# Two-block transformer: forgetting attention, gated feed-forward, delta-rule and differential attention

A Trainium2 kernel in raw Bass, and a series of changes to it. Each change is traced through the code, then its result is given.

The sync engine streams 136 weight units in pairs through the four-slot ring `RAW`, and the Pool engine splits each unit into a float32r high part `HI` and a remainder `LO`. The PE multiplies both parts with the split activations `GH` and `GL` as three products per tile, while the Vector engine evacuates PSUM with the RMS factor `RB` and the Scalar engine does squares, roots, exponentials, Silu and copies. A first mixer, a feed-forward and a second mixer (delta-rule scan plus differential attention) follow one another and reuse one SBUF arena through overlapping placements. The order between engines, and much of the order within one, is written by hand as counted semaphores: `w_landed`, `hi_made`, `unit_split` and `unit_done` run the weight ring, and the later stages have counts of their own.

## The inputs

The reference program's inputs, by name, type and shape:

~~~text
x: float32 [1, 512, 1024]
norm_mix_g: float32 [1, 1024]
w_in: float32 [1, 1024, 2568]
f_bias: float32 [1, 8]
sg_ln_g: float32 [1, 8, 64]
sg_w: float32 [1, 8, 128, 128]
sg_b: float32 [1, 8, 128]
w_out: float32 [1, 1024, 1024]
norm_ffn_g: float32 [1, 1024]
w_up: float32 [1, 1024, 5632]
w_conv: float32 [1, 3, 5632]
b_conv: float32 [1, 5632]
w_down: float32 [1, 2816, 1024]
norm_final_g: float32 [1024]
norm_gain_2: float32 [1, 1024]
w_in_2: float32 [1, 1024, 4104]
conv_w_2: float32 [1, 4, 1536]
a_log_2: float32 [1, 4]
dt_bias_2: float32 [1, 4]
dn_out_gain_2: float32 [1, 128]
q_gain_2: float32 [1, 64]
k_gain_2: float32 [1, 64]
lambda_q1_2: float32 [1, 64]
lambda_k1_2: float32 [1, 64]
lambda_q2_2: float32 [1, 64]
lambda_k2_2: float32 [1, 64]
df_out_gain_2: float32 [1, 128]
w_out_2: float32 [1, 1024, 1024]
~~~

## The kernel

This version passes the check below. Parts that the changes do not touch are left out, as marked.

~~~python
from contextlib import ExitStack
import numpy as np
import concourse.bass as bass
from concourse import mybir
F32 = mybir.dt.float32
F32R = mybir.dt.float32r
ALU = mybir.AluOpType
ACT = mybir.ActivationFunctionType
AX_X = mybir.AxisListType.X
P = 128
T = 512
D = 1024
KC = D // P
NB = T // P
HD = 64
CH = 64
FF = 2816
NFF = FF // P
EPS = 1e-6
NEG = -1e30
LEVELS = 6
LAMBDA_INIT = 0.2
U_VB = 0
U_VA = 4
U_F = 8
U_QK = 9
U_UA = 17
U_WO = 21
U_UP = 29
U_DN = U_UP + 2 * NFF
U_BA = U_DN + NFF
U_KQV = U_BA + 1
U_DFV = U_KQV + 12
U_DFQK = U_DFV + 4
U_Z = U_DFQK + 8
U_WO2 = U_Z + 8
UNITS = U_WO2 + 8
RING = 4
G_F = 0
G_QK = 1
G_UA = 9
G_WO = 13
G_UP = 21
G_DN = G_UP + 2 * NFF
G_BA = G_DN + KC
G_KQV = G_BA + 1
G_DFQK = G_KQV + 12
G_Z = G_DFQK + 8
G_WO2 = G_Z + 8
_at = 0
def _cols(n):
    global _at
    _at += n
    return _at - n
C_GMIX, C_GFFN, C_GFIN, C_GN2 = (_cols(KC) for _ in range(4))
C_SGG = _cols(4)
C_FCW = _cols(2 * NFF * 3)
C_FCB = _cols(2 * NFF)
C_DCW = _cols(12 * 4)
C_FB, C_ALOG, C_DTB, C_DNG, C_QG, C_KG, C_DFG = (_cols(1) for _ in range(7))
C_LAM = _cols(4)
NPAR = _at
K_ID, K_ONE, K_HALF, K_CAUSAL, K_GNEG, K_LV = 0, 128, 256, 384, 896, 1024
NCON = K_LV + 128 * LEVELS
# ... lines 65 to 74 left out
def _level(b, l):
    return [(what, (x, l)) for what in ("Y", "Z", "X") if l or what != "Z" for x in (b, b + 1)]
def _prepare(b):
    unit = [("dfqk", 2 * b + n) for n in range(4)]
    return ([("T", b), ("T", b + 1), unit[0]] + _level(b, 0) + _level(b, 1) + [unit[1]] + _level(b, 2)
            + [unit[2]] + _level(b, 3) + [unit[3]] + _level(b, 4) + _level(b, 5) + [("W", b), ("W", b + 1)])
def step(b, l):
    return (b // 2) * 2 * LEVELS + 2 * l + b % 2
# ... lines 83 to 91 left out
PCOL = [P * i * (i + 1) // 2 for i in range(NB)]
PALL = P * NB * (NB + 1) // 2
def build(nc, x_t, wstream, params, consts, sgw_t, sgb, out_t):
    with ExitStack() as ctx:
        here = [16512]
        def place(name, shape, dt, at=None):
            size = 4 * int(np.prod(shape[1:]))
            if at is None:
                at = here[0]
                here[0] += (size + 31) // 32 * 32
            return nc.alloc_sbuf_tensor_at(name, shape, dt, offset=at)
        def sem(name):
            return ctx.enter_context(nc.semaphore(name))
        X = place("X", [P, KC, T], F32)
        GH = place("GH", [P, KC, T], F32R)
        GL = place("GL", [P, KC, T], F32R)
        RAW = place("RAW", [P, RING, 1024], F32)
        HI = place("HI", [P, RING, 1024], F32R)
        LO = place("LO", [P, RING, 1024], F32R)
        CON = place("CON", [P, NCON], F32)
        PAR = place("PAR", [P, NPAR], F32)
        RB = place("RB", [P, T], F32)
        SM = place("SM", [P, 320], F32)
        arena = here[0]
        KB = 1024
        MT = place("MT", [P, 8, T], F32, arena)
        KT1 = place("KT1", [P, 4, T], F32, arena + 16 * KB)
        VA = place("VA", [P, NB, 512], F32, arena + 24 * KB)
        VB = place("VB", [P, NB, 512], F32, arena + 32 * KB)
        P1 = place("P1", [P, 2, PALL], F32, arena + 40 * KB)
        PT1 = place("PT1", [P, NB, T], F32, arena + 50 * KB)
        NCB = place("NCB", [P, 2, T], F32, arena + 58 * KB)
        NCD = place("NCD", [P, 2, T], F32, arena + 62 * KB)
        SGW = place("SGW", [P, 8, P], F32, arena + 66 * KB)
        SGB = place("SGB", [P, 4, P], F32, arena + 70 * KB)
        FR = place("FR", [P, 3, T], F32, arena + 72 * KB)
        SQV = place("SQV", [P, NB, 512], F32, arena + 78 * KB)
        AH = place("AH", [P, NFF, T], F32R, arena)
        AL = place("AL", [P, NFF, T], F32R, arena + 44 * KB)
        AB = place("AB", [P, 2, T + 2], F32, arena + 88 * KB)
        YC = place("YC", [P, 2, T], F32, arena + 88 * KB + 4128)
        SQ = place("SQ", [P, 2, T], F32, arena + 96 * KB + 96)
        ACC = SQ[:, 1, :]
        assert arena + 100 * KB + 96 <= 229368, arena
        KT = place("KT", [P, 4, T], F32, arena)
        QT = place("QT", [P, 4, T], F32, arena + 8 * KB)
        VT = place("VT", [P, 4, T], F32, arena + 16 * KB)
        EG = place("EG", [P, 4, T], F32, arena + 24 * KB)
        AQK = place("AQK", [P, NB, 4, P], F32, arena + 32 * KB)
        KDEC = place("KDEC", [P, NB, 4, P], F32, arena + 40 * KB)
        TR = arena + 48 * KB
        NT = place("NT", [P, 2, 4, P], F32, TR)
        XI = place("XI", [P, 2, 4, P], F32, TR + 4 * KB)
        XT = place("XT", [P, 2, 4, P], F32, TR + 8 * KB)
        YM = place("YM", [P, 2, 4, P], F32, TR + 12 * KB)
        KBE = place("KBE", [P, 2, 4, P], F32, TR + 16 * KB)
        VBT = place("VBT", [P, 2, 4, P], F32, TR + 20 * KB)
        CB = place("CB", [P, 2, T + 4], F32, TR)
        R1 = place("R1", [P, T], F32, TR + 5 * KB)
        R2 = place("R2", [P, T], F32, TR + 7 * KB)
        R3 = place("R3", [P, T], F32, TR + 9 * KB)
        BR = place("BR", [P, T], F32, TR + 11 * KB)
        SQ2 = place("SQ2", [P, 2, T], F32, TR + 13 * KB)
        NR2 = place("NR2", [P, 2, T], F32, TR + 17 * KB)
        P0 = place("P0", [P, 2, PALL], F32, TR)
        PB = place("PB", [P, PALL], F32, TR + 10 * KB)
        PT2 = place("PT2", [P, NB, T], F32, TR + 15 * KB)
        DQ = place("DQ", [P, 4, T], F32, arena + 72 * KB)
        DK = place("DK", [P, 4, T], F32, arena + 80 * KB)
        DV = place("DV", [P, NB, 512], F32, arena + 88 * KB)
        RS = place("RS", [P, T], F32, arena + 96 * KB)
        SQD = place("SQD", [P, T], F32, arena + 96 * KB)
        NRD = place("NRD", [P, T], F32, arena + 98 * KB)
        ZT = place("ZT", [P, 8, T], F32, arena + 32 * KB)
        ST = place("ST", [P, 4, P], F32, arena + 96 * KB)
        SQO = place("SQO", [P, 8, T], F32, TR)
        NRO = place("NRO", [P, 8, T], F32, arena + 80 * KB)
        PS = [ctx.enter_context(nc.psum_tensor(f"bank{b}", [P, 512], F32)) for b in range(8)]
        EPSC = SM[:, 0:4]
        RCOL = SM[:, 4:8]
        MX = SM[:, 8:24].rearrange("p (a b) -> p a b", a=2)
        SU = SM[:, 24:40].rearrange("p (a b) -> p a b", a=2)
        RC = SM[:, 40:56].rearrange("p (a b) -> p a b", a=2)
        LP, LE, NEGLAM = SM[:, 56:58], SM[:, 58:60], SM[:, 60:61]
        EA = SM[:, 61:62]
        S1 = SM[:, 62:64]
        LNS, LNV = SM[:, 64:96], SM[:, 96:128]
        COLS = SM[:, 128:192].rearrange("p (b q h) -> p b q h", b=NB, q=4)
        MXA = SM[:, 192:200]
        IDENT, ONES, HALF = (CON[:, c:c + P] for c in (K_ID, K_ONE, K_HALF))
        CAUSAL = CON[:, K_CAUSAL:K_CAUSAL + 512]
        GNEG = CON[:, K_GNEG:K_GNEG + P]
        def level_mask(l):
            return CON[:, K_LV + P * l:K_LV + P * (l + 1)]
        def par(c, n=1, p0=0, p1=P):
            return PAR[p0:p1, c:c + n]
        def heads(ap):
            return ap.rearrange("p (h c) -> p h c", h=4)
        x_landed = [sem(f"x_landed{k}") for k in range(KC)]
        par_landed, con_landed = sem("par_landed"), sem("con_landed")
        sg_landed = sem("sg_landed")
        w_landed = [sem("w_landed0"), sem("w_landed1")]
        hi_made, unit_split, unit_done = sem("hi_made"), sem("unit_split"), sem("unit_done")
        stored = sem("stored")
        sq_made, sq_added, ss_made = sem("sq_made"), sem("sq_added"), sem("ss_made")
        rms_made, rb_ready = sem("rms_made"), sem("rb_ready")
        gh_made, gl_made, x_updated = sem("gh_made"), sem("gl_made"), sem("x_updated")
        gemm_freed = sem("gemm_freed")
        rcol_mm, rcol_made = sem("rcol_mm"), sem("rcol_made")
        v_chain, a_chain = sem("v_chain"), sem("a_chain")
        eps_made = sem("eps_made")
        vb_freed, va_freed = sem("vb_freed"), sem("va_freed")
        ln_centered, ln_squared, ln_summed, ln_root, vn_ready = (
            sem(n) for n in ("ln_centered", "ln_squared", "ln_summed", "ln_root", "vn_ready"))
        sgw_masked = sem("sgw_masked")
        f_made, f_log, negc_ready = sem("f_made"), sem("f_log"), sem("negc_ready")
        gelu_made = sem("gelu_made")
        ncb_mm, ncb_made = sem("ncb_mm"), sem("ncb_made")
        s_made, max_made, exp_made, p_ready = (sem(n) for n in ("s_made", "max_made", "exp_made", "p_ready"))
        pt_mm, pt_freed, pv_made, attended = (sem(n) for n in ("pt_mm", "pt_freed", "pv_made", "attended"))
        gate_mm, gated = sem("gate_mm"), sem("gated")
        conv_started, conv_made = sem("conv_started"), sem("conv_made")
        silu_ff, ff_made, ah_made, al_made = (sem(n) for n in ("silu_ff", "ff_made", "ah_made", "al_made"))
        down_done = sem("down_done")
        lam_prod, lam_mm, lam_exp, lam_made = (sem(n) for n in ("lam_prod", "lam_mm", "lam_exp", "lam_made"))
        ba_v, ba_a, rows_ready = sem("ba_v"), sem("ba_a"), sem("rows_ready")
        cb_zero = sem("cb_zero")
        cv_a, cv_v, cv_s = sem("cv_a"), sem("cv_v"), sem("cv_s")
        cols_mm, cols_made, gcb_mm, gcb_made = (sem(n) for n in ("cols_mm", "cols_made", "gcb_mm", "gcb_made"))
        dfv_freed = sem("dfv_freed")
        l2_sq, l2_mm, l2_rt, l2_made = (sem(n) for n in ("l2_sq", "l2_mm", "l2_rt", "l2_made"))
        qn_sq, qn_mm, qn_rt, qn_made = (sem(n) for n in ("qn_sq", "qn_mm", "qn_rt", "qn_made"))
        tk_mm, tv_mm, g_mm, aq_mm = (sem(n) for n in ("tk_mm", "tv_mm", "g_mm", "aq_mm"))
        d_made, d_exp, eg_made, kd_made, vbt_made, nt_made, qe_made = (
            sem(n) for n in ("d_made", "d_exp", "eg_made", "kd_made", "vbt_made", "nt_made", "qe_made"))
        y_mm, ym_made, z_mm, xi_made, xt_mm, xt_made = (
            sem(n) for n in ("y_mm", "ym_made", "z_mm", "xi_made", "xt_mm", "xt_made"))
        u_mm, w_mm, uw_made = sem("u_mm"), sem("w_mm"), sem("uw_made")
        st_made, ws_mm, vn_made, ot_mm, kv_mm, od_made = (
            sem(n) for n in ("st_made", "ws_mm", "vn_made", "ot_mm", "kv_mm", "od_made"))
        ds_mm, dmax, dexp, dw_made = (sem(n) for n in ("ds_mm", "dmax", "dexp", "dw_made"))
        dpt_mm, dpt_freed, dpv_mm, dpv_freed = (sem(n) for n in ("dpt_mm", "dpt_freed", "dpv_mm", "dpv_freed"))
        silu_z = sem("silu_z")
        o_sq, o_mm, o_rt, o_made = (sem(n) for n in ("o_sq", "o_mm", "o_rt", "o_made"))
        def bank_of(g):
            return PS[g % 2]
        block = ctx.enter_context(nc.Block())
        @block.sync
        def _(sp):
            for k in range(KC):
                sp.dma_start(X[:, k, :], x_t[P * k:P * (k + 1), :]).then_inc(x_landed[k], 16)
            def load(pair, slot):
                sp.dma_start(RAW[:, 2 * slot:2 * slot + 2, :],
                             wstream[pair].rearrange("p (a n) -> p a n", a=2)).then_inc(w_landed[slot], 16)
            load(0, 0)
            load(1, 1)
            with sp.Fori(1, UNITS // 4) as i:
                for s in range(2):
                    sp.wait_ge(unit_split, 4 * i + (2 * s - 2))
                    sp.dma_start(RAW[:, 2 * s:2 * s + 2, :],
                                 wstream[bass.ds(2 * i + s, 1)].rearrange("o p (a n) -> p (o a) n", a=2))\
                      .then_inc(w_landed[s], 16)
            for m in range(KC):
                sp.wait_ge(gemm_freed, G_WO2 + m + 1)
                sp.dma_start(out_t[P * m:P * (m + 1), :], X[:, m, :]).then_inc(stored, 16)
            sp.wait_ge(stored, 16 * KC)
        @block.gpsimd
        def _(pool):
            def split(slot, done, unit):
                pool.wait_ge(w_landed[slot // 2], done)
                pool.tensor_tensor(HI[:, slot, :].rearrange("p (a n) -> p a n", n=P),
                                   RAW[:, slot, :].rearrange("p (a n) -> p a n", n=P),
                                   ONES.unsqueeze(1).to_broadcast([P, KC, P]), ALU.mult).then_inc(hi_made, 1)
                pool.wait_ge(hi_made, unit + 1)
                pool.tensor_tensor(LO[:, slot, :], RAW[:, slot, :], HI[:, slot, :].bitcast(F32),
                                   ALU.subtract).then_inc(unit_split, 1)
            pool.wait_ge(con_landed, 16)
            for s in range(RING):
                split(s, 16, s)
            with pool.Fori(1, UNITS // 4) as i:
                for s in range(RING):
                    pool.wait_ge(unit_done, 4 * i + (s - RING + 1))
                    split(s, 16 * i + 16, 4 * i + s)
        @block.tensor
        def _(pe):
            def three(out, w, x, k, first, last, flip=False):
                (wh, wl), (xh, xl) = w, x
                for n, (a, b) in enumerate(((wh, xh), (wh, xl), (wl, xh))):
                    if flip:
                        a, b = b, a
                    mm = pe.matmul(out, a, b, start=(first and n == 0), stop=(last and n == 2))
                return mm
            def ring(u, blk, n=P):
                s = u % RING
                return HI[:, s, n * blk:n * (blk + 1)], LO[:, s, n * blk:n * (blk + 1)]
            def product(u, g, split0):
                pe.wait_ge(unit_split, u + 1)
                if g >= 2:
                    pe.wait_ge(gemm_freed, g - 1)
                for k in range(KC):
                    pe.wait_ge(gl_made, split0 + k + 1)
                    mm = three(bank_of(g)[:, :], ring(u, k), (GH[:, k, :], GL[:, k, :]), k, k == 0, k == KC - 1)
                mm.then_inc(unit_done, 1)
            def product_tokens(u0, banks, split0):
                for u in range(u0, u0 + 4):
                    pe.wait_ge(unit_split, u + 1)
                    for kk in range(2):
                        k = 2 * (u - u0) + kk
                        pe.wait_ge(gl_made, split0 + k + 1)
                        for b in range(NB):
                            mm = three(PS[banks[b]][:, :], ring(u, kk, 512),
                                       (GH[:, k, P * b:P * (b + 1)], GL[:, k, P * b:P * (b + 1)]),
                                       k, k == 0, k == KC - 1, flip=True)
                    mm.then_inc(unit_done, 1)
            def sum_squares(n):
                pe.wait_ge(sq_added, KC * (n + 1))
                pe.matmul(PS[7][:, :], ONES, ACC, start=True, stop=True).then_inc(ss_made, 1)
            def token_columns(n, bank):
                pe.wait_ge(rb_ready, n)
                for b in range(NB):
                    mm = pe.matmul(PS[bank][:, b:b + 1], RB[0:1, P * b:P * (b + 1)], ONES[0:1, 0:1],
                                   start=True, stop=True)
                mm.then_inc(rcol_mm, 1)
            pe.wait_ge(con_landed, 16)
            sum_squares(0)
            product_tokens(U_VB, (2, 3, 4, 5), 0)
            token_columns(1, 7)
            pe.wait_ge(rcol_made, 1)
            product_tokens(U_VA, (6, 7, 0, 1), 0)
            pe.wait_ge(va_freed, 4)
            product(U_F, G_F, 0)
            def scores(h):
                pe.wait_ge(negc_ready, 1)
                if h >= 1:
                    pe.wait_ge(ncb_made, h)
                pe.matmul(PS[7][:, :], IDENT[0:8, h:h + 1].to_broadcast([8, P]), FR[0:8, 2, :],
                          start=True, stop=True).then_inc(ncb_mm, 1)
                pe.wait_ge(gemm_freed, G_QK + 2 * (h // 2) + 2)
                pe.wait_ge(vb_freed, 4)
                r = 64 * (h % 2)
                for i in range(NB):
                    s = NB * h + i
                    if s >= 2:
                        pe.wait_ge(exp_made, s - 1)
                    pe.matmul(PS[2 + s % 2][:, 0:P * (i + 1)], MT[r:r + 64, 4 + h // 2, P * i:P * (i + 1)],
                              KT1[r:r + 64, h // 2, 0:P * (i + 1)], start=True, stop=True).then_inc(s_made, 1)
            def turn(h):
                for i in range(NB):
                    n = NB * h + i
                    pe.wait_ge(p_ready, n + 1)
                    if n >= 2:
                        pe.wait_ge(pt_freed, n - 1)
                    for j in range(i + 1):
                        mm = pe.transpose(PS[4 + n % 2][:, P * j:P * (j + 1)],
                                          P1[:, h % 2, PCOL[i] + P * j:PCOL[i] + P * (j + 1)], IDENT)
                    mm.then_inc(pt_mm, 1)
            def attend(h):
                pe.wait_ge(pt_freed, NB * (h + 1))
                if h % 2 == 0 and h >= 2:
                    pe.wait_ge(attended, h // 2)
                r = 64 * (h % 2)
                for j in range(NB):
                    mm = pe.matmul(PS[6][r:r + 64, P * j:T], VB[:, j, 64 * h:64 * (h + 1)], PT1[:, j, P * j:T],
                                   start=(j == 0), stop=(j == NB - 1))
                mm.then_inc(pv_made, 1)
# ... lines 357 to 411 left out
            def lam():
                pe.wait_ge(lam_prod, 1)
                pe.matmul(PS[2][:, 0:2], ONES[0:64, :], LP[0:64, :], start=True, stop=True).then_inc(lam_mm, 1)
                token_columns(4, 3)
            def rows_to_columns():
                pe.wait_ge(rows_ready, 1)
                for b in range(NB):
                    mm = pe.transpose(PS[4][:, P * b:P * (b + 1)], RS[:, P * b:P * (b + 1)], IDENT)
                mm.then_inc(cols_mm, 1)
                for h in range(4):
                    if h >= 2:
                        pe.wait_ge(gcb_made, h - 1)
                    pe.matmul(PS[2 + h % 2][:, :], IDENT[0:4, h:h + 1].to_broadcast([4, P]), RS[0:4, :],
                              start=True, stop=True).then_inc(gcb_mm, 1)
            def head_sums(t):
                pe.wait_ge(l2_sq, t + 1)
                if t >= 2:
                    pe.wait_ge(l2_rt, t - 1)
                else:
                    pe.wait_ge(gcb_made, 4)
                pe.matmul(PS[2 + t % 2][:, :], ONES, SQ2[:, t % 2, :], start=True, stop=True).then_inc(l2_mm, 1)
            def qk_sums(n):
                pe.wait_ge(qn_sq, n + 1)
                pe.matmul(bank_of(G_DFQK + n)[:, :], HALF, SQD[:, :], start=True, stop=True).then_inc(qn_mm, 1)
            def blk(b):
                return slice(P * b, P * (b + 1))
            def banks_for(b):
                return (PS[2 + 3 * (b % 2)], PS[3 + 3 * (b % 2)], PS[4 + 3 * (b % 2)])
            def token_major(b):
                A, B, C = banks_for(b)
# ... lines 442 to 461 left out
            def inverse_y(b, l):
                A = banks_for(b)[0]
                s = b % 2
                if l == 0:
                    pe.wait_ge(nt_made, b + 1)
                else:
                    pe.wait_ge(xi_made, step(b, l - 1) + 1)
                for h in range(4):
                    rhs = IDENT if l == 0 else XI[:, s, h, :]
                    mm = pe.matmul(A[:, blk(h)], NT[:, s, h, :], rhs, start=True, stop=True)
                mm.then_inc(y_mm, 1)
            def inverse_z(b, l):
                s = b % 2
                pe.wait_ge(ym_made, step(b, l) + 1)
                pe.wait_ge(xt_made, step(b, l - 1) + 1)
                for h in range(4):
                    mm = pe.matmul(banks_for(b)[1][:, blk(h)], XT[:, s, h, :], YM[:, s, h, :], start=True, stop=True)
                mm.then_inc(z_mm, 1)
            def inverse_x(b, l):
                pe.wait_ge(xi_made, step(b, l) + 1)
                if l >= 1:
                    pe.wait_ge(xt_made, step(b, l - 1) + 1)
                for h in range(4):
                    mm = pe.transpose(banks_for(b)[2][:, blk(h)], XI[:, b % 2, h, :], IDENT)
                mm.then_inc(xt_mm, 1)
            def solve(b):
                A, B, C = banks_for(b)
# ... lines 489 to 497 left out
            def scan(i):
# ... lines 499 to 502 left out
                if i >= 1:
                    pe.wait_ge(od_made, i)
                for h in range(4):
                    mm = pe.matmul(PS[6][r:r + 64, blk(h)], KT[:, h, P * b + r:P * b + r + 64], ST[:, h, :],
# ... lines 507 to 529 left out
            def df_turn(h):
                for i in range(NB):
                    n = NB * h + i
                    pe.wait_ge(dw_made, n + 1)
                    if n >= 1:
                        pe.wait_ge(dpt_freed, n)
                    for j in range(i + 1):
                        mm = pe.transpose(PS[4][:, blk(j)], P0[:, h % 2, PCOL[i] + P * j:PCOL[i] + P * (j + 1)], IDENT)
                    mm.then_inc(dpt_mm, 1)
            def df_attend(h):
                pe.wait_ge(dpt_freed, NB * (h + 1))
                if h >= 1:
                    pe.wait_ge(dpv_freed, h)
                for j in range(NB):
                    mm = pe.matmul(PS[5][:, P * j:T], DV[:, j, blk(h)], PT2[:, j, P * j:T],
                                   start=(j == 0), stop=(j == NB - 1))
                mm.then_inc(dpv_mm, 1)
            def out_sums(t):
                pe.wait_ge(o_sq, t + 1)
                if t >= 2:
                    pe.wait_ge(o_rt, t - 1)
                pe.matmul(PS[2 + t % 2][:, :], ONES, SQO[:, t, :], start=True, stop=True).then_inc(o_mm, 1)
            for what, n in MIX2_ORDER:
                if what == "lam":
# ... lines 554 to 601 left out
        def _(act):
            act.dma_start(PAR[:, :], params).then_inc(par_landed, 16)
            act.dma_start(CON[:, :], consts).then_inc(con_landed, 16)
            act.dma_start(SGW[:, :, :], sgw_t).then_inc(sg_landed, 16)
            for e in range(2):
                act.dma_start(SGB[64 * e:64 * e + 64, :, :],
                              sgb[:, e, :].unsqueeze(0).to_broadcast([64, 4, P])).then_inc(sg_landed, 16)
            act.wait_ge(par_landed, 16)
            act.wait_ge(eps_made, 4)
            def square_tile(n, k):
                if KC * n + k >= 1:
                    act.wait_ge(sq_added, KC * n + k)
                act.activation(SQ[:, 0, :], X[:, k, :], ACT.Square).then_inc(sq_made, 1)
            def root(n):
                act.wait_ge(ss_made, n + 1)
                act.activation(RB[:, :], PS[7][:, :], ACT.Sqrt, scale=1.0 / D, bias=EPSC[:, 0:1])\
                   .then_inc(rms_made, 1)
            def high(src, k, gain=None):
                act.activation(GH[:, k, :], src, ACT.Copy, scale=1.0 if gain is None else par(gain + k))\
                   .then_inc(gh_made, 1)
# ... lines 622 to 685 left out
            def feed_forward(t):
                for gv in range(2):
                    act.wait_ge(gemm_freed, 2 * t + (G_UP + gv + 1))
                    act.activation(YC[:, gv, :], AB[:, gv, 2:T + 2], ACT.Identity,
                                   scale=PAR[:, bass.ds(6 * t + (C_FCW + 3 * gv + 2), 1)],
                                   bias=PAR[:, bass.ds(2 * t + (C_FCB + gv), 1)]).then_inc(conv_started, 1)
                act.wait_ge(conv_made, 2 * t + 1)
                act.activation(YC[:, 0, :], YC[:, 0, :], ACT.Silu).then_inc(silu_ff, 1)
                act.wait_ge(ff_made, t + 1)
                act.activation(AH[:, bass.ds(t, 1), :], YC[:, 0:1, :], ACT.Copy).then_inc(ah_made, 1)
# ... lines 696 to 708 left out
            def rows():
                act.activation(EA[0:4, :], par(C_ALOG, 1, 0, 4), ACT.Exp).then_inc(ba_a, 1)
                act.wait_ge(ba_v, 1)
                act.activation(R2[0:4, :], R1[0:4, :], ACT.Abs).then_inc(ba_a, 1)
# ... lines 713 to 720 left out
            def tile_of(t):
                return (KT, QT, VT)[t // 4][:, t % 4, :]
            for what, n in MIX2_ORDER:
# ... lines 724 to 742 left out
                        act.activation(DV[:, b, :], PS[bank][:, :], ACT.Copy, scale=RCOL[:, b:b + 1])\
                           .then_inc(dfv_freed, 1)
                elif what == "l2":
                    act.wait_ge(cv_s, n + 1)
                    if n >= 2:
                        act.wait_ge(l2_mm, n - 1)
                    act.activation(SQ2[:, n % 2, :], tile_of(n), ACT.Square).then_inc(l2_sq, 1)
                    act.wait_ge(l2_mm, n + 1)
                    if n >= 2:
                        act.wait_ge(l2_made, n - 1)
                    act.activation(NR2[:, n % 2, :], PS[2 + n % 2][:, :], ACT.Sqrt, scale=1.0 if n < 4 else 128.0,
                                   bias=EPSC[:, 0:1] if n < 4 else EPSC[:, 1:2]).then_inc(l2_rt, 1)
                elif what == "dfqk" or (what == "A" and n == 0):
                    if what == "dfqk":
                        m = n - 1
                    else:
                        m = 7
                    if m >= 0:
                        tile = (DQ if m % 2 == 0 else DK)[:, m // 2, :]
                        act.wait_ge(gemm_freed, G_DFQK + m + 1)
                        if m >= 1:
                            act.wait_ge(qn_mm, m)
                        act.activation(SQD[:, :], tile, ACT.Square).then_inc(qn_sq, 1)
                        act.wait_ge(qn_mm, m + 1)
                        if m >= 1:
                            act.wait_ge(qn_made, m)
                        act.activation(NRD[:, :], bank_of(G_DFQK + m)[:, :], ACT.Sqrt,
                                       scale=1.0 if m % 2 == 0 else 1.0 / HD,
                                       bias=EPSC[:, 2:3] if m % 2 == 0 else EPSC[:, 0:1]).then_inc(qn_rt, 1)
                elif what == "T":
                    act.wait_ge(d_made, n + 1)
                    act.activation(NT[:, n % 2, :, :], NT[:, n % 2, :, :], ACT.Exp).then_inc(d_exp, 1)
                    act.activation(EG[:, :, P * n:P * (n + 1)], EG[:, :, P * n:P * (n + 1)], ACT.Exp)\
                       .then_inc(eg_made, 1)
                elif what == "X":
                    b, l = n
                    act.wait_ge(xt_mm, step(b, l) + 1)
                    act.activation(XT[:, b % 2, :, :], heads(PS[4 + 3 * (b % 2)][:, :]), ACT.Copy)\
                       .then_inc(xt_made, 1)
                elif what == "W":
                    act.wait_ge(u_mm, n + 1)
                    act.activation(VT[:, :, P * n:P * (n + 1)], heads(PS[2 + 3 * (n % 2)][:, :]), ACT.Copy)\
                       .then_inc(uw_made, 1)
                    act.wait_ge(w_mm, n + 1)
                    act.activation(KT[:, :, P * n:P * (n + 1)], heads(PS[3 + 3 * (n % 2)][:, :]), ACT.Copy)\
                       .then_inc(uw_made, 1)
                elif what == "scan":
                    act.wait_ge(ot_mm, n + 1)
                    act.activation(QT[:, :, CH * n:CH * (n + 1)],
                                   PS[6][:, 0:4 * CH].rearrange("p (h c) -> p h c", h=4), ACT.Copy)\
                       .then_inc(od_made, 1)
                elif what == "B":
                    if n >= 1:
                        act.wait_ge(dpv_mm, n)
                    for i in range(NB):
                        m = NB * n + i
                        act.wait_ge(dpt_mm, m + 1)
                        act.activation(PT2[:, 0:i + 1, P * i:P * (i + 1)],
                                       PS[4][:, 0:P * (i + 1)].rearrange("p (j c) -> p j c", c=P),
                                       ACT.Copy).then_inc(dpt_freed, 1)
                elif what == "C":
                    act.wait_ge(dpv_mm, n + 1)
                    act.activation(DQ[:, n, :], PS[5][:, :], ACT.Copy).then_inc(dpv_freed, 1)
                elif what == "silu":
                    for t in range(8):
                        act.wait_ge(gemm_freed, G_Z + t + 1)
                        act.activation(ZT[:, t, :], ZT[:, t, :], ACT.Silu).then_inc(silu_z, 1)
                    act.wait_ge(od_made, 8)
                    act.wait_ge(dpv_freed, 4)
                    for t in range(8):
                        act.activation(SQO[:, t, :], (QT, DQ)[t // 4][:, t % 4, :], ACT.Square).then_inc(o_sq, 1)
                    act.wait_ge(unit_done, U_WO2)
                    for t in range(8):
                        act.wait_ge(o_mm, t + 1)
                        act.activation(NRO[:, t, :], PS[2 + t % 2][:, :], ACT.Sqrt, scale=1.0 / P,
                                       bias=EPSC[:, 0:1]).then_inc(o_rt, 1)
                    for t in range(8):
                        act.wait_ge(o_made, t + 1)
                        high((QT, DQ)[t // 4][:, t % 4, :], t)
                if what == "A":
                    for i in range(NB):
                        w = P * (i + 1)
                        if n >= 2:
                            act.wait_ge(dpt_mm, NB * (n - 2) + i + 1)
                        if n >= 1:
                            act.wait_ge(dw_made, NB * (n - 1) + i + 1)
                        else:
                            act.wait_ge(uw_made, 8)
                        for c in range(2):
                            e = 2 * (NB * n + i) + c
                            dst = P0[:, n % 2, PCOL[i]:PCOL[i] + w] if c == 0 else PB[:, PCOL[i]:PCOL[i] + w]
                            act.wait_ge(dmax, e + 1)
                            act.activation(dst, PS[2 + c][:, 0:w], ACT.Exp, scale=-1.0,
                                           bias=MX[:, n % 2, 2 * i + c:2 * i + c + 1],
                                           accum_out=SU[:, n % 2, 2 * i + c:2 * i + c + 1]).then_inc(dexp, 1)
        @block.vector
        def _(dve):
            chain = [0]
            def then(ins):
                chain[0] += 1
                ins.then_inc(v_chain, 1)
                dve.wait_ge(v_chain, chain[0])
            for c, v in enumerate((EPS, 128 * EPS, 64 * EPS, 1.0)):
                dve.memset(EPSC[:, c:c + 1], v).then_inc(eps_made, 1)
            dve.wait_ge(par_landed, 16)
            dve.wait_ge(con_landed, 16)
            def low(src, k, n, gain=None):
                dve.wait_ge(gh_made, KC * n + k + 1)
                if gain is None:
                    dve.tensor_tensor(GL[:, k, :], src, GH[:, k, :].bitcast(F32), ALU.subtract).then_inc(gl_made, 1)
                else:
                    dve.scalar_tensor_tensor(GL[:, k, :], src, par(gain + k), GH[:, k, :].bitcast(F32),
                                             ALU.mult, ALU.subtract).then_inc(gl_made, 1)
            def add_square(n, k):
                dve.wait_ge(sq_made, KC * n + k + 1)
                if k == 0:
                    if n:
                        dve.wait_ge(ss_made, n)
                    dve.tensor_copy(ACC, SQ[:, 0, :]).then_inc(sq_added, 1)
                else:
                    dve.wait_ge(sq_added, KC * n + k)
                    dve.tensor_tensor(ACC, ACC, SQ[:, 0, :], ALU.add).then_inc(sq_added, 1)
            def invert_rms(n):
                dve.wait_ge(rms_made, n + 1)
                dve.reciprocal(RB[:, :], RB[:, :]).then_inc(rb_ready, 1)
                dve.wait_ge(rb_ready, n + 1)
            def evacuate(g, unit, out, rows=P):
                dve.wait_ge(unit_done, unit + 1)
                dve.tensor_tensor(out, bank_of(g)[0:rows, :], RB[0:rows, :], ALU.mult).then_inc(gemm_freed, 1)
                dve.wait_ge(gemm_freed, g + 1)
            for k in range(KC):
                low(X[:, k, :], k, 0, C_GMIX)
                add_square(0, k)
            dve.wait_ge(sg_landed, 48)
            dve.memset(SGW[64:128, :, 0:64], 0.0).then_inc(sgw_masked, 1)
            invert_rms(0)
# ... lines 879 to 881 left out
            def over_group(col):
                return col.unsqueeze(2).to_broadcast([P, 32, HD])
            dve.wait_ge(va_freed, 4)
            then(dve.tensor_reduce(LNS, groups, AX_X, ALU.add))
# ... lines 886 to 900 left out
            def biased_max(h, i):
                s = NB * h + i
                S = PS[2 + s % 2]
# ... lines 904 to 913 left out
            def normalise(h, i):
                e = h % 2
                p = P1[:, e, PCOL[i]:PCOL[i] + P * (i + 1)]
                dve.wait_ge(exp_made, NB * h + i + 1)
                then(dve.reciprocal(RC[:, e, i:i + 1], SU[:, e, i:i + 1]))
                dve.tensor_scalar(p, p, RC[:, e, i:i + 1], None, ALU.mult).then_inc(p_ready, 1)
            for what, n in MIX1_ORDER:
# ... lines 921 to 934 left out
                elif what == "A":
                    dve.wait_ge(ncb_made, n + 1)
                    then(dve.tensor_tensor(heads(NCD[:, n % 2, :]), heads(NCB[:, n % 2, :]),
                                           CAUSAL[:, 384:512].unsqueeze(1).to_broadcast([P, 4, P]), ALU.add))
                    biased_max(n, 0)
                    for i in range(1, NB):
# ... lines 941 to 946 left out
                elif what == "gate":
                    dve.wait_ge(gate_mm, n + 1)
                    dve.wait_ge(gelu_made, n + 1)
                    then(dve.scalar_tensor_tensor(heads(SQV[:, n, :]), heads(PS[n % 2][:, :]), par(C_SGG + n),
                                                  SGB[:, n, :].unsqueeze(1).to_broadcast([P, 4, P]),
                                                  ALU.mult, ALU.add))
                    dve.tensor_tensor(MT[:, n, :], MT[:, n, :], SQV[:, n, :], ALU.mult).then_inc(gated, 1)
# ... lines 954 to 1004 left out
            def rows():
# ... lines 1006 to 1010 left out
                then(dve.tensor_tensor(R1[0:4, :], R1[0:4, :], R2[0:4, :], ALU.add))
                then(dve.tensor_scalar(R1[0:4, :], R1[0:4, :], EA[0:4, :], -1.0, ALU.mult, ALU.mult))
                for c in range(T // CH):
                    last = dve.tensor_tensor_scan(RS[0:4, CH * c:CH * (c + 1)], ONES[0:4, 0:CH],
                                                  R1[0:4, CH * c:CH * (c + 1)], 0.0, ALU.mult, ALU.add)
                then(last)
# ... lines 1017 to 1020 left out
                dve.tensor_tensor(R1[0:4, :].rearrange("p (c n) -> p c n", n=CH),
                                  rows_by_chunk[:, :, CH - 1:CH].to_broadcast([4, T // CH, CH]),
                                  rows_by_chunk, ALU.subtract).then_inc(ba_v, 1)
                dve.wait_ge(ba_a, 7)
                dve.wait_ge(ba_v, 3)
                dve.tensor_tensor(RS[64:68, :], R3[32:36, :], RS[32:36, :], ALU.mult).then_inc(rows_ready, 1)
            def tile_of(t):
                return (KT, QT, VT)[t // 4][:, t % 4, :]
            def over_head(col):
                return col.unsqueeze(2).to_broadcast([P, 4, P])
            def block_inputs(b):
                s = b % 2
                A, B, C = (heads(PS[n + 3 * s][:, :]) for n in (2, 3, 4))
# ... lines 1034 to 1036 left out
                then(dve.tensor_tensor(NT[:, s, :, :], EG[:, :, cols], over_head(COLS[:, b, 0, :]), ALU.subtract))
                dve.tensor_tensor(NT[:, s, :, :], NT[:, s, :, :], GNEG.unsqueeze(1).to_broadcast([P, 4, P]),
                                  ALU.add).then_inc(d_made, 1)
                dve.wait_ge(tk_mm, b + 1)
# ... lines 1041 to 1051 left out
            def masked_y(b, l):
                A = PS[2 + 3 * (b % 2)]
# ... lines 1054 to 1058 left out
                if l == 0:
                    dve.wait_ge(ym_made, step(b, l) + 1)
                    dve.tensor_tensor(XI[:, b % 2, :, :], IDENT.unsqueeze(1).to_broadcast([P, 4, P]),
                                      YM[:, b % 2, :, :], ALU.subtract).then_inc(xi_made, 1)
            def next_inverse(b, l):
                dve.wait_ge(z_mm, (b // 2) * 2 * (LEVELS - 1) + 2 * (l - 1) + b % 2 + 1)
                dve.wait_ge(xi_made, step(b, l - 1) + 1)
                dve.tensor_tensor(XI[:, b % 2, :, :], XI[:, b % 2, :, :], heads(PS[3 + 3 * (b % 2)][:, :]),
                                  ALU.subtract).then_inc(xi_made, 1)
            def normalise_qk(m):
                tile = (DQ if m % 2 == 0 else DK)[:, m // 2, :]
                dve.wait_ge(qn_rt, m + 1)
                then(dve.reciprocal(NRD[:, :], NRD[:, :]))
                dve.scalar_tensor_tensor(tile, tile, par(C_QG if m % 2 == 0 else C_KG), NRD[:, :],
                                         ALU.mult, ALU.mult).then_inc(qn_made, 1)
            def masked_max(h, i, c):
                e = 2 * (NB * h + i) + c
                w = P * (i + 1)
                dve.wait_ge(ds_mm, e + 1)
                dve.tensor_tensor_reduce(PS[2 + c][:, 0:w], PS[2 + c][:, 0:w], CAUSAL[:, 512 - w:512], -1.0, 3e38,
                                         ALU.add, ALU.min, MX[:, h % 2, 2 * i + c:2 * i + c + 1]).then_inc(dmax, 1)
            def difference(h, i):
                cols = slice(PCOL[i], PCOL[i] + P * (i + 1))
                rc = RC[:, h % 2, 2 * i:2 * i + 2]
                dve.wait_ge(dexp, 2 * (NB * h + i) + 2)
                then(dve.reciprocal(rc, SU[:, h % 2, 2 * i:2 * i + 2]))
                dve.tensor_scalar(P0[:, h % 2, cols], P0[:, h % 2, cols], rc[:, 0:1], None, ALU.mult)
                then(dve.tensor_scalar(S1[:, 0:1], rc[:, 1:2], NEGLAM, None, ALU.mult))
                dve.scalar_tensor_tensor(P0[:, h % 2, cols], PB[:, cols], S1[:, 0:1], P0[:, h % 2, cols],
                                         ALU.mult, ALU.add).then_inc(dw_made, 1)
# ... lines 1089 to 1185 left out
def _tiles(w):
    k, n = w.shape
    return w.reshape(k // P, P, n // P, P).transpose(2, 1, 0, 3).reshape(n // P, P, 1024)
def _moving(w):
    return w.reshape(4, 2, P, 512).transpose(0, 2, 1, 3).reshape(4, P, 1024)
def _padded(parts):
    out = np.zeros((D, P), np.float32)
    for at, w in parts:
        out[:, at:at + w.shape[1]] = w
    return _tiles(out)
# ... lines 1196 to 1214 left out
    def columns(at, v):
        v = v.reshape(-1, P).T
        p[:, at:at + v.shape[1]] = v
# ... lines 1218 to 1237 left out
def kernel(**inputs):
# ... lines 1239 to 1250 left out
    args = [nc.dram_tensor(name, a.shape, F32, kind="ExternalInput").ap() for name, a in arrays.items()]
    args.append(nc.dram_tensor("out_t", (D, T), F32, kind="ExternalOutput").ap())
# ... lines 1253 to 1256 left out
~~~

## The check

Each version is built for the chip and then run in the instruction-level simulator with its race detector on. The run must end, and the outputs must be finite and agree with the reference within bounds. A version can fail by a data race (a PSUM bank conflict among them), a semaphore race, a deadlock, NaN or inf, wrong values, a read of memory that it has not written, or a refusal by the build. The simulator fills memory that was never written with NaN and refuses most reads of bytes that still belong to an earlier tile.

## Change 1, to the kernel above

~~~diff
--- before.py
+++ after.py
@@ -259,9 +259,7 @@
         def _(pool):
             def split(slot, done, unit):
                 pool.wait_ge(w_landed[slot // 2], done)
-                pool.tensor_tensor(HI[:, slot, :].rearrange("p (a n) -> p a n", n=P),
-                                   RAW[:, slot, :].rearrange("p (a n) -> p a n", n=P),
-                                   ONES.unsqueeze(1).to_broadcast([P, KC, P]), ALU.mult).then_inc(hi_made, 1)
+                pool.tensor_copy(HI[:, slot, :], RAW[:, slot, :]).then_inc(hi_made, 1)
                 pool.wait_ge(hi_made, unit + 1)
                 pool.tensor_tensor(LO[:, slot, :], RAW[:, slot, :], HI[:, slot, :].bitcast(F32),
                                    ALU.subtract).then_inc(unit_split, 1)
~~~

On the Pool engine, `split` now fills `HI` from `RAW` with a `tensor_copy` instead of a `tensor_tensor` multiply by `ONES`. Two things are to be checked: whether the copy into the float32r tile `HI` rounds `RAW` as the multiply did, so that `HI` and `LO` still add up to the weight, and whether the waits on `w_landed` and `hi_made` still order every access to `RAW` and `HI`.

The multiply read `RAW` as `F32` and scaled it by `ONES`, and 1.0 times a value is that value. The copy `pool.tensor_copy(HI[:, slot, :], RAW[:, slot, :])` also reads `F32` and writes the `F32R` tile `HI`, the same 1024 elements per partition. Any rounding lies in the write to `HI`, which is common to both. `LO` is `RAW` minus the stored `HI` read back through `bitcast(F32)`, so the pair still represents the weight.

Slots 0 and 1 wait on `w_landed[0]`, slots 2 and 3 on `w_landed[1]`, at 16 and then `16 * i + 16`; each load adds 16. The subtraction waits on `hi_made` at `unit + 1`, so the copy has finished before `HI` is read. `unit_split` counts the subtraction, and the sync engine reloads a `RAW` pair only at `unit_split` 4i-2 or 4i, after both reads. Trip i rewrites `HI` slot s after `unit_done` 4i+s-3, raised by the last matmul of that slot's previous unit, and matmuls complete in program order. Every access stays ordered.

Verdict: it passes the check.

Result: the version passed the check.

## Change 2, on top of change 1

~~~diff
--- before.py
+++ after.py
@@ -173,7 +173,7 @@
         SU = SM[:, 24:40].rearrange("p (a b) -> p a b", a=2)
         RC = SM[:, 40:56].rearrange("p (a b) -> p a b", a=2)
         LP, LE, NEGLAM = SM[:, 56:58], SM[:, 58:60], SM[:, 60:61]
-        EA = SM[:, 61:62]
+        EA, PST = SM[:, 61:62], SM[:, 200:201]
         S1 = SM[:, 62:64]
         LNS, LNV = SM[:, 64:96], SM[:, 96:128]
         COLS = SM[:, 128:192].rearrange("p (b q h) -> p b q h", b=NB, q=4)
@@ -192,7 +192,7 @@
         sg_landed = sem("sg_landed")
         w_landed = [sem("w_landed0"), sem("w_landed1")]
         hi_made, unit_split, unit_done = sem("hi_made"), sem("unit_split"), sem("unit_done")
-        stored = sem("stored")
+        stored, pool_started = sem("stored"), sem("pool_started")
         sq_made, sq_added, ss_made = sem("sq_made"), sem("sq_added"), sem("ss_made")
         rms_made, rb_ready = sem("rms_made"), sem("rb_ready")
         gh_made, gl_made, x_updated = sem("gh_made"), sem("gl_made"), sem("x_updated")
@@ -259,11 +259,12 @@
         def _(pool):
             def split(slot, done, unit):
                 pool.wait_ge(w_landed[slot // 2], done)
+                pool.wait_ge(pool_started, 1)
                 pool.tensor_copy(HI[:, slot, :], RAW[:, slot, :]).then_inc(hi_made, 1)
                 pool.wait_ge(hi_made, unit + 1)
                 pool.tensor_tensor(LO[:, slot, :], RAW[:, slot, :], HI[:, slot, :].bitcast(F32),
                                    ALU.subtract).then_inc(unit_split, 1)
-            pool.wait_ge(con_landed, 16)
+            pool.memset(PST[0:1, :], 0.0).then_inc(pool_started, 1)
             for s in range(RING):
                 split(s, 16, s)
             with pool.Fori(1, UNITS // 4) as i:
@@ -805,8 +806,6 @@
                     for t in range(8):
                         act.wait_ge(gemm_freed, G_Z + t + 1)
                         act.activation(ZT[:, t, :], ZT[:, t, :], ACT.Silu).then_inc(silu_z, 1)
-                    act.wait_ge(od_made, 8)
-                    act.wait_ge(dpv_freed, 4)
                     for t in range(8):
                         act.activation(SQO[:, t, :], (QT, DQ)[t // 4][:, t % 4, :], ACT.Square).then_inc(o_sq, 1)
                     act.wait_ge(unit_done, U_WO2)
~~~

The Pool engine's start-up wait on `con_landed` gives way to a memset of `PST` that `split` awaits through `pool_started`, and the Scalar engine's waits on `od_made` and `dpv_freed` before the `SQO` squares are removed. Two things are to be checked: whether no Pool instruction needs `CON` and `PST` overlaps no live column of `SM`, and whether the writes of `QT` and `DQ` are complete before `ACT.Square` reads them.

In the version it starts from, `split` copies `RAW` to `HI` and subtracts `HI` from `RAW`; the memset reads nothing. None of the three takes a view of `CON`. `SM` has 320 columns and its printed views end with `MXA = SM[:, 192:200]`, so none of them holds column 200. The one `pool_started` increment satisfies every wait at 1. This place holds.

Squares 0 to 3 read `QT`, written by the `scan` copies; squares 4 to 7 read `DQ[:, 0..3, :]`, written by the four "C" copies. `df_attend(3)` waits for `dpt_freed` 16 and `dpv_freed` 3 before `dpv_mm` reaches 4, and the fourth "C" copy waits for that 4. The Scalar queue is FIFO, so this covers `DQ` rows 0 to 2 and each `QT` copy issued ahead of the sixteenth `PT2` copy.

The fourth copy writes `DQ[:, 3, :]` and raises `dpv_freed` to 4, which no printed line now awaits. The Silu waits on `gemm_freed` lead back to `unit_done`, not to it. The square with t = 7 reads that row on issue order alone, which is a data race.

Verdict: it fails with a data race.

Result: the version failed with a data race.

~~~text
RaceCondition: Single-core race (core 0)
READ(DQ_98) without proper synchronization with prior op WRITE(DQ_98) which is Activation instruction #422, but this READ is only synchronized with Activation instructions through #421.
Prior Instruction I-5336 : ACT Activation wait:S[dpv_mm]>=4 out=[dt.float32@DQ_98_set+1536:[[2048, 128], [1, 512]]] in=[dt.float32@bank5_set:[[512, 128], [1, 512]], 0, 1, 0] func=ActivationFunctionType.Copy  update:S[dpv_freed]++1
Current Instruction I-5360 : ACT Activation out=[dt.float32@SQO_106_set+3584:[[4096, 128], [1, 512]]] in=[dt.float32@DQ_98_set+1536:[[2048, 128], [1, 512]], 0, 1, 0] func=ActivationFunctionType.Square  update:S[o_sq]++1
~~~

## Change 3, to the kernel above

~~~diff
--- before.py
+++ after.py
@@ -173,7 +173,7 @@
         SU = SM[:, 24:40].rearrange("p (a b) -> p a b", a=2)
         RC = SM[:, 40:56].rearrange("p (a b) -> p a b", a=2)
         LP, LE, NEGLAM = SM[:, 56:58], SM[:, 58:60], SM[:, 60:61]
-        EA = SM[:, 61:62]
+        EA, PST = SM[:, 61:62], SM[:, 200:201]
         S1 = SM[:, 62:64]
         LNS, LNV = SM[:, 64:96], SM[:, 96:128]
         COLS = SM[:, 128:192].rearrange("p (b q h) -> p b q h", b=NB, q=4)
@@ -192,7 +192,7 @@
         sg_landed = sem("sg_landed")
         w_landed = [sem("w_landed0"), sem("w_landed1")]
         hi_made, unit_split, unit_done = sem("hi_made"), sem("unit_split"), sem("unit_done")
-        stored = sem("stored")
+        stored, pool_started = sem("stored"), sem("pool_started")
         sq_made, sq_added, ss_made = sem("sq_made"), sem("sq_added"), sem("ss_made")
         rms_made, rb_ready = sem("rms_made"), sem("rb_ready")
         gh_made, gl_made, x_updated = sem("gh_made"), sem("gl_made"), sem("x_updated")
@@ -265,7 +265,7 @@
                 pool.wait_ge(hi_made, unit + 1)
                 pool.tensor_tensor(LO[:, slot, :], RAW[:, slot, :], HI[:, slot, :].bitcast(F32),
                                    ALU.subtract).then_inc(unit_split, 1)
-            pool.wait_ge(con_landed, 16)
+            pool.memset(PST[0:1, :], 0.0).then_inc(pool_started, 1)
             for s in range(RING):
                 split(s, 16, s)
             with pool.Fori(1, UNITS // 4) as i:
~~~

The Pool engine's wait on `con_landed` before its first `split` is replaced by a memset of the new column `PST` that increments the new semaphore `pool_started`. Two things are to be checked: whether `PST` shares no column of `SM` with a value in use, its memset needing no waiter, and whether the DMA into `CON` is ordered before the first read of `ONES` in `split`.

`SM` has 320 columns and the printed views end with `MXA = SM[:, 192:200]`, so `PST`, column 200, overlaps none of them. The memset writes one element on partition 0, no instruction reads it, and no line waits on `pool_started`. It needs no waiter, and it orders nothing.

`ONES` is `CON[:, 128:256]`, filled by `act.dma_start(CON[:, :], consts)`, which adds 16 to `con_landed`. The first `split` reads `ONES` after a single wait, `w_landed[0]` at 16. That count comes from `load(0, 0)` on the sync queue, which never waits on `con_landed`. By the Trainium skill, "DMA: Bandwidth & Descriptors", only the full 16 means that a DMA's data has all landed, and here `w_landed[0]` counts a different DMA, on another queue.

The PE and the Vector engine do wait for `con_landed` at 16. The Pool engine hears from the PE only through `unit_done`, first awaited at 1 in trip i = 1, after four splits have run. The multiply of unit 0 therefore reads `CON` with nothing placing it after the DMA's write. That is a data race, and on a chip `ONES` could be stale.

Verdict: it fails with a data race.

Result: the version failed with a data race.

~~~text
RaceCondition: Single-core race (core 0)
READ(CON_55) without proper synchronization with prior op WRITE(CON_55) that updates con_landed to 16, but this READ only waited on con_landed >= 0. The prior op is SDMA packets on HWDGE queue of Activation (qActDynamicHW) engines 0,1,2,3,4,5,6,7,8,9,10,11,12,13,14,15 (#1 on engine 0).
Prior Instruction I-4514 : ACT DMACopy out=[dt.float32@CON_55_set:[[1792, 128], [1, 1792]]] in=[dt.float32@consts_set:[[1792, 128], [1, 1792]]] queue=qActDynamicHW mode=Copy oob_is_err=True cce_op=AluOpType.bypass single_packet=False ant_dge_precooked=True  update:S[con_landed]+=16
[cut]
~~~

## Change 4, on top of change 1

~~~diff
--- before.py
+++ after.py
@@ -263,7 +263,6 @@
                 pool.wait_ge(hi_made, unit + 1)
                 pool.tensor_tensor(LO[:, slot, :], RAW[:, slot, :], HI[:, slot, :].bitcast(F32),
                                    ALU.subtract).then_inc(unit_split, 1)
-            pool.wait_ge(con_landed, 16)
             for s in range(RING):
                 split(s, 16, s)
             with pool.Fori(1, UNITS // 4) as i:
@@ -805,8 +804,6 @@
                     for t in range(8):
                         act.wait_ge(gemm_freed, G_Z + t + 1)
                         act.activation(ZT[:, t, :], ZT[:, t, :], ACT.Silu).then_inc(silu_z, 1)
-                    act.wait_ge(od_made, 8)
-                    act.wait_ge(dpv_freed, 4)
                     for t in range(8):
                         act.activation(SQO[:, t, :], (QT, DQ)[t // 4][:, t % 4, :], ACT.Square).then_inc(o_sq, 1)
                     act.wait_ge(unit_done, U_WO2)
~~~

The Pool engine no longer waits on `con_landed` before its first `split`, and the Scalar engine no longer waits on `od_made` and `dpv_freed` before squaring `QT` and `DQ` into `SQO`. Two things are to be checked: whether the last copies into `QT` and `DQ` are complete before `ACT.Square` reads them, and whether nothing the Pool engine executes reads `CON`.

Squares 0 to 3 read `QT`, written by eight `scan` copies, and squares 4 to 7 read `DQ[:, 0..3, :]`, written by four "C" copies; all of these run on the Scalar engine. `df_attend(3)` waits for `dpt_freed` 16 and `dpv_freed` 3, then raises `dpv_mm` to 4, and the fourth "C" copy waits for that 4. With a FIFO Scalar queue, this settles `DQ` rows 0 to 2 and every `QT` copy issued ahead of the sixteenth `PT2` copy.

The fourth copy itself lies past all of these. It writes `DQ[:, 3, :]` and takes `dpv_freed` to 4; the largest count any printed line still awaits is 3, in `df_attend`. The `gemm_freed` waits of the Silu loop rest on `evacuate` and `unit_done`. Square t = 7 reads `DQ[:, 3, :]` after eight Silus and seven squares have been issued, but no awaited increment shows the write complete.

In `split`, the copy reads `RAW` and the subtraction reads `RAW` and `HI`. No Pool operand lies in `CON`, so that place holds, and the race on `DQ` remains.

Verdict: it fails with a data race.

Result: the version failed with a data race.

~~~text
RaceCondition: Single-core race (core 0)
READ(DQ_98) without proper synchronization with prior op WRITE(DQ_98) which is Activation instruction #422, but this READ is only synchronized with Activation instructions through #421.
Prior Instruction I-5327 : ACT Activation wait:S[dpv_mm]>=4 out=[dt.float32@DQ_98_set+1536:[[2048, 128], [1, 512]]] in=[dt.float32@bank5_set:[[512, 128], [1, 512]], 0, 1, 0] func=ActivationFunctionType.Copy  update:S[dpv_freed]++1
Current Instruction I-5351 : ACT Activation out=[dt.float32@SQO_106_set+3584:[[4096, 128], [1, 512]]] in=[dt.float32@DQ_98_set+1536:[[2048, 128], [1, 512]], 0, 1, 0] func=ActivationFunctionType.Square  update:S[o_sq]++1
~~~

## Change 5, on top of change 1

~~~diff
--- before.py
+++ after.py
@@ -263,7 +263,6 @@
                 pool.wait_ge(hi_made, unit + 1)
                 pool.tensor_tensor(LO[:, slot, :], RAW[:, slot, :], HI[:, slot, :].bitcast(F32),
                                    ALU.subtract).then_inc(unit_split, 1)
-            pool.wait_ge(con_landed, 16)
             for s in range(RING):
                 split(s, 16, s)
             with pool.Fori(1, UNITS // 4) as i:
~~~

The Pool engine's wait on `con_landed` before its first `split` is removed, leaving `w_landed` as the first wait in its program. Two things are to be checked: whether every operand of the two instructions in `split` is covered by `w_landed`, `hi_made` or `unit_done`, and whether the other engines that read `CON` have their own ordering after its DMA.

In the version it starts from, `split` has two instructions: a copy from `RAW` to `HI`, and a subtraction from `RAW` and `HI` into `LO`. The `RAW` slot is covered by `w_landed[slot // 2]` at 16, then at `16 * i + 16`, with 16 added by each load. The read of `HI` is covered by `hi_made` at `unit + 1`. The first four writes of `HI` and `LO` have no earlier reader; in trip i, slot s waits for `unit_done` 4i+s-3, raised by the last matmul on that slot's previous unit. No operand lies in `CON`, so both instructions are fully ordered without `con_landed`.

`CON` supplies `IDENT`, `ONES`, `HALF`, `CAUSAL`, `GNEG` and the level masks. The PE runs `pe.wait_ge(con_landed, 16)` before `sum_squares(0)`, and the Vector engine runs `dve.wait_ge(con_landed, 16)` before its first `low`. The printed Scalar activations read `X`, `PAR`, `SM`, the arena and PSUM, and the sync engine moves only `X` and `RAW`. Neither waiting engine relied on the Pool wait, and fewer waits cannot close a circle. Both places hold.

Verdict: it passes the check.

Result: the version passed the check.
